# A change to a kernel

A Trainium2 kernel in Tile. Each change is traced through the code before it is run; then its result is given, and at the end why.

## The inputs

From the reference program:

~~~python
D_MODEL = 1024
BATCH = 1
SEQ = 256
DEPTH = 2
GRID_W = 64
CTX_LEN = 256
F32 = jnp.float32
EPS = 1e-6
NEG_INF = -1e30
HEAD_DIM = 64
ROPE_THETA = 10000.0
RET_HEADS = 4
RET_DK = 64
RET_DV = 128
RET_CHUNK = 128
WIN_HEADS = 8
WIN_KV_HEADS = 2
WINDOW = 128
WIN_BLOCK = 128
NA_HEADS = 8
NA_KH = 8
NA_KW = 16
NA_QCOLS = 16
NA_BAND = NA_QCOLS + NA_KW
GDN_HEADS = 4
GDN_DK = 128
GDN_DV = 128
GDN_CHUNK = 64
SHORT_CONV = 3
N_BRANCH = 4
BRANCH_W = 512
N_EXPERTS = 32
N_GROUPS = 8
EXPERTS_PER_GROUP = N_EXPERTS // N_GROUPS
TOP_K = 2
D_EXPERT = 512
MOE_BLOCK = 128
IN_NAMES = tuple(n for n, _ in IN_LAYOUT)
IN_OFFSETS = tuple(sum(w for _, w in IN_LAYOUT[:i + 1]) for i in range(len(IN_LAYOUT) - 1))
D_IN = sum(w for _, w in IN_LAYOUT)
GDN_QKV = 2 * GDN_HEADS * GDN_DK + GDN_HEADS * GDN_DV
kernel_name = 'hybrid_prefix_dit_retention_window_natten_gdn_moe'
~~~

The reference program's inputs, by name, type and shape:

~~~text
x: float32 [1, 256, 1024]
c: float32 [1, 1024]
ctx: float32 [1, 256, 1024]
c_ctx: float32 [1024]
w_mod: float32 [2, 1024, 6144]
b_mod: float32 [2, 6144]
norm1: float32 [2, 1024]
norm2: float32 [2, 1024]
w_in: float32 [2, 1024, 5904]
ret_decay: float32 [2, 2, 4]
ret_gn: float32 [2, 512]
win_qnorm: float32 [2, 64]
win_knorm: float32 [2, 64]
win_sink: float32 [2, 8]
na_qnorm: float32 [2, 64]
na_knorm: float32 [2, 64]
na_rpb: float32 [2, 8, 15, 31]
gdn_conv: float32 [2, 3, 1536]
gdn_a_log: float32 [2, 2, 4]
gdn_dt_bias: float32 [2, 2, 4]
gdn_norm: float32 [2, 128]
w_branch: float32 [2, 4, 512, 1024]
w_merge: float32 [2, 1024, 4096]
w_out: float32 [2, 1024, 1024]
w_router: float32 [1024, 32]
router_bias: float32 [32]
w_e_gate: float32 [2, 32, 1024, 512]
w_e_up: float32 [2, 32, 1024, 512]
w_e_down: float32 [2, 32, 512, 1024]
~~~

## The kernel

This version passes the check below. Parts that the changes do not touch are left out, as marked.

~~~python
import itertools
from collections import deque
from contextlib import ExitStack, contextmanager
import numpy as np
import concourse.bass as bass
from concourse import mybir
from concourse.bass import ds
F32 = mybir.dt.float32
F32R = mybir.dt.float32r
I32 = mybir.dt.int32
AF = mybir.ActivationFunctionType
OP = mybir.AluOpType
# ... lines 13 to 15 left out
D = 1024
# ... lines 17 to 21 left out
FKB, RKB, WLO = 152, 56, 32
FSEG = (16, 16, 16, 16, 8, 80)
RSEG = (16, 16, 8, 8, 8)
KB = lambda a, b: (a * 256, b * 256)
ZDENSE, ZIN, ZPRJ, ZRAW = KB(16, FKB), KB(16, 48), KB(103, FKB), KB(0, 16)
# ... lines 27 to 31 left out
ZW = (KB(16, 104), KB(16, 122))
ZMIX = (KB(104, FKB), KB(122, FKB))
ZYK = (KB(95, 103), KB(122, FKB))
# ... lines 35 to 46 left out
def shaped(v, shape):
    if len(shape) == 3:
        v = v.rearrange("p (a b) -> p a b", a=shape[1])
    elif len(shape) == 4:
        v = v.rearrange("p (a b c) -> p a b c", a=shape[1], b=shape[2])
    elif len(shape) == 5:
        v = v.rearrange("p (a b c d) -> p a b c d", a=shape[1], b=shape[2], c=shape[3])
    return v
class Arena:
    UNIT = 64
    def __init__(self, pool, segs, dt, name):
# ... lines 58 to 62 left out
        for i, (n, e) in enumerate(zip(segs, ends)):
            self.seg.append([int(e - n) // self.UNIT, int(e) // self.UNIT, None])
# ... lines 65 to 73 left out
    def alloc(self, shape, lo=0, hi=None, first=False):
        n = int(np.prod(shape[1:]))
        u = -(-n // self.UNIT)
        zone = ((lo, hi),) if isinstance(lo, int) else lo
        best = None
        for o in itertools.chain(*(range(a // self.UNIT, (self.n if b is None else b // self.UNIT) - u + 1)
                                   for a, b in zone)):
            if not any(a <= o and o + u <= b for a, b, _ in self.seg):
                continue
            m = 0
            for f in self.freed[o:o + u]:
                if f is None:
                    m = None
                    break
                m = max(m, f)
            if m is not None and (best is None or m < best[0]):
                best = (m, o)
                if m == 0 or first:
                    break
        assert best is not None, ("arena full", shape, sum(f is None for f in self.freed) * self.UNIT * 4 // 1024,
                                  len(self.live))
        o = best[1]
        for i in range(o, o + u):
            self.freed[i] = None
        a, t = next((a, t) for a, b, t in self.seg if a <= o < b)
        v = shaped(t[:, (o - a) * self.UNIT:(o - a) * self.UNIT + n], shape)
        self.live[id(v)] = (v, o, u, shape)
        return v
    def since(self, lo, n):
        return max(self.freed[lo // self.UNIT:(lo + n) // self.UNIT])
    def free(self, *views):
        for v in views:
            _, o, u, _ = self.live.pop(id(v))
            self.clock += 1
            for i in range(o, o + u):
                self.freed[i] = self.clock
class Net:
    def __init__(self, tc, ctx, a, dbg):
# ... lines 112 to 118 left out
        self.F = Arena(self.big, [k * 256 for k in FSEG], F32, "arenaF")
# ... lines 120 to 124 left out
        self.zone = ZDENSE
        self.pre = {}
        self.filler = iter(())
# ... lines 128 to 155 left out
    def consts(self):
# ... lines 157 to 190 left out
        self.xd = self.dram.tile([512, D], F32, name="xd")
# ... lines 192 to 206 left out
    def wsplit(self, src, eng=None):
# ... lines 208 to 211 left out
        for j in range(0, kk, h):
# ... lines 213 to 217 left out
            self.F.free(r)
# ... lines 219 to 221 left out
    def win_chunk(self, l, col, n, eng=None):
        if (l, col) not in self.pre:
            self.pre[l, col] = self.wsplit(self.a['w_in'][l].rearrange("(p k) n -> p k n", k=8)[:, :, col:col + n], eng)
        return self.pre.pop((l, col))
    def ahead(self, l, col, n, eng=None):
        self.pre[l, col] = self.win_chunk(l, col, n, eng)
    def mm3(self, ps, L, R, first, last):
        mm = self.nc.tensor.matmul
        mm(ps, L[0], R[0], start=first, stop=False)
        mm(ps, L[0], R[1], start=False, stop=False)
        return mm(ps, L[1], R[0], start=False, stop=last)
    def chunk(self, make, groups, reg):
        for n, (f, after) in enumerate(groups):
            ps = make()
            for k in range(8):
                m = self.mm3(ps, *f(k), k == 0, k == 7)
            with self.tc.issue_after(m.ins):
                after(ps)
            done = n == len(groups) - 1
            if done:
                self.R.free(*reg)
            yield done
    def run(self, work):
        for _ in work:
            pass
    def feed(self, n=1, whole=False):
        swap = lambda: (self.sects, self.tails)
        mine = swap()
        self.sects, self.tails = self.other
        while n > 0 or (whole and self.mid):
            done = next(self.rest, None)
            if done is None:
                break
            self.mid = not done
# ... lines 256 to 262 stand in the diff
        c0 = 2048 * r
        for j in range(4):
            b = a['b_mod'][l:l + 1, c0 + 512 * j:c0 + 512 * j + 512]
            nc.sync.dma_start(sb[32 * j:32 * j + 32], bass.AP(tensor=b.tensor, offset=b.offset, ap=[[0, 32], [1, 512]]))
# ... lines 267 to 278 stand in the diff
        if keep:
            self.mod0 = sb
        else:
            nc.sync.dma_start(self.modd[l][r], sb)
            self.F.free(sb)
        yield
    def fill(self):
        next(self.filler, None)
    def cols(self, l):
        nc = self.nc
        self.pcol = self.sm("pcol", (128, 48), 1)
        nc.sync.dma_start(self.pcol, self.a['pcol'][l])
        self.conv = self.sm("conv", (128, 12, 3), 1)
        self.tsc(self.conv.rearrange("p a b -> p (a b)"), self.pcol[:, 0:36], 0.5)
        mc = self.sm("mc", (128, 2, 2, 8), 1)
        if l:
            v = self.modd[l][0].rearrange("(w h z) (p k) -> h p w z k", w=2, h=2, k=8)
            for h in range(2):
                for s in range(2):
                    nc.sync.dma_start(mc[64 * h:64 * h + 64, s], v[h, :, :, s])
        else:
            ps = self.pst("pmc", 32).rearrange("p (k w s) -> p k w s", k=8, w=2)
            sb = self.mod0.rearrange("q (p k) -> q k p", k=8)
            for k in range(8):
                for h in range(2):
                    sel = self.ident.rearrange("p (w c) -> p w c", w=2)[:, :, 32 * h:32 * h + 2]
                    nc.tensor.matmul(ps[64 * h:64 * h + 64, k], sb[:, k], sel, start=True, stop=True)
            nc.vector.tensor_copy(mc, ps.rearrange("p k w s -> p s w k"))
            self.F.free(self.mod0)
        A = self.sm("A1", (128, 2, 8), 1)
        for s in range(2):
            self.stt(A[:, s], mc[:, 1 - s, 1], 1.0, self.pcol[:, 40:48], OP.add, OP.mult)
        self.mod1 = (A, mc)
    def rnorm(self, out, x):
        ss = self.sm("ss", (128, 2))
        self.nc.scalar.activation(out, x, AF.Square, accum_out=ss[:, 0:1])
        self.rsq(ss[:, 1:2], ss[:, 0:1], 1.0 / D, 1)
        self.tsc(out, x, ss[:, 1:2])
    def norm_x(self, x):
        nc = self.nc
        xT = self.big_(8, 512)
        for t in range(4):
            xx = x(t)
            sq = self.big_(D)
            self.rnorm(sq, xx)
            self.F.free(xx)
# ... lines 325 to 334 left out
            self.F.free(sq)
# ... lines 336 to 338 left out
    def hidden(self, l, xT):
# ... lines 340 to 355 left out
        self.F.free(xT)
    def norm_h(self, l, x, more):
# ... lines 358 to 361 left out
        with self.use(5):
            for t in range(4):
# ... lines 364 to 369 left out
                self.rsq(ss[:, 3:4], ss[:, 2:3], 1.0 / D, 1)
# ... lines 371 to 398 left out
    def step(self, new=None, first=False):
# ... lines 400 to 402 left out
        if started or (not first and hasattr(new, "__next__") and next(new, 0) is None):
            self.tails.append(new)
# ... lines 405 to 407 left out
    def projT(self, l, col, n, c0, sink, halves=False):
        w, reg = self.win_chunk(l, col, n)
        cs = [slice(m * 128, m * 128 + 128) for m in range(n // 128)]
        if halves:
            pp = [self.pdt() for _ in cs]
            for c, m in itertools.product((0, 256), range(len(pp))):
# ... lines 414 to 418 left out
            self.R.free(*reg)
            return
        self.run(self.chunk(lambda: self.pdt()[:, :512 - c0],
# ... lines 422 to 432 left out
    def use(self, bufs, *zone, first=False):
        self.sects.append((bufs, {}, zone or self.zone, first))
        yield
        for _, regions in self.sects.pop()[1].values():
            self.F.free(*regions)
    def rot(self, tag, n, bufs):
        _, rings, zone, first = self.sects[-1]
        if tag not in rings:
            rings[tag] = [0, [self.F.alloc((128, n), *zone, first=first) for _ in range(bufs)]]
# ... lines 442 to 444 left out
    def s2(self, name, shape=(128, 512)):
        return shaped(self.rot("s2", 512, self.sects[-1][0])[:, :int(np.prod(shape[1:]))], shape)
    def sm(self, name, shape, bufs=2):
# ... lines 448 to 450 left out
        return shaped(self.rot(name, n, bufs), shape)
    def big_(self, *shape):
        return self.F.alloc((128,) + shape, *self.zone)
# ... lines 454 to 471 left out
    def params(self, l):
# ... lines 473 to 490 left out
        wq, wk = prow[:, 32:96], prow[:, 96:160]
        self.tsc(wq, wq, 0.125)
# ... lines 493 to 496 left out
        for j, g in enumerate((wq, wk)):
# ... lines 498 to 519 left out
    def gdn_ab(self, l, tiles):
# ... lines 521 to 527 left out
        for n, (k, h) in enumerate(itertools.product(range(2), self.hT)):
# ... lines 529 to 599 left out
    def gdn(self, l, tiles):
# ... lines 601 to 607 left out
        def systems(hp, zone):
            with self.use(4, *zone):
                AT[hp], A[hp] = self.gdn_at(l, hp, tiles, P[hp][0])
            Y[hp] = self.gdn_inv(l, hp, AT[hp], zone)
        def solve(hp):
            self.feed(FD[l][hp], True)
            XX = self.gdn_xx(l, hp, *Y[hp])
            with self.use(4, *ZCH):
                self.gdn_lev(l, AT[hp], XX)
            self.F.free(AT[hp])
            self.nc.sync.dma_start(XX[:, 0][:, :, c2], A[hp][:, :, c2])
            return XX
        def scan(hp, XX):
            kq, kn, vn, rq, sg = P[hp]
            self.drain()
            o = self.F.alloc((128, 4, 2, 128), *ZCH, first=True)
            with self.use(4, *ZCH, first=True):
                self.gdn_scan(l, hp, tiles, kq, kn, vn, XX[:, 0], XX[:, 1], o)
            self.F.free(XX, kq, kn, vn)
            with self.use(4, *ZCH):
                self.gdn_fin(l, hp, tiles, o, rq, sg)
        proj(0)
        systems(0, ZCH)
        proj(1)
        XX = solve(0)
        systems(1, ZC2)
        scan(0, XX)
        scan(1, solve(1))
    def gdn_proj(self, l, hp, tiles):
        nc = self.nc
        c0 = 128 * tiles[0]
        zin = KB(16 + 16 * hp, 32 + 16 * hp)
        kq = self.F.alloc((128, 2, 4, 2, 128), *zin, first=True)
        kn = self.F.alloc((128, 4, 2, 128), *zin, first=True)
        vn = self.F.alloc((128, 4, 2, 128), *zin, first=True)
        rk = self.sm("rk", [128, 2, 4])
        rq = self.sm("rq", [128, 2, 4])
        ssk = self.sm("ssk", [128, 2, 4])
        ssq = self.sm("ssq", [128, 2, 4])
# ... lines 647 to 652 stand in the diff
            jk = self.sm("jk", (128, 128), 2)
            for c in range(4):
                nc.scalar.activation(jk, pt[:, c], AF.Square, accum_out=ssk[:, m, c:c + 1])
            self.rsq(rk[:, m], ssk[:, m], 1.0, 4)
            self.tt(kn[:, :, m], pt, rk[:, m][:, :, None].to_broadcast([128, 4, 128]), OP.mult)
            yield
            p2 = self.pkt("pkt2").rearrange("p (c n) -> p c n", c=4)
            for c in range(4):
                nc.tensor.transpose(p2[:, c], kn[:, c, m], self.ident)
            nc.scalar.activation(kq[:, m, :, 0], p2, AF.Copy)
# ... lines 663 to 674 stand in the diff
            for i, c in enumerate(tiles):
                nc.tensor.transpose(pt[:, i], q[:, i], self.ident)
                nc.scalar.activation(jk, pt[:, i], AF.Square, accum_out=ssq[:, m, c:c + 1])
            t0 = tiles[0]
            self.rsq(rq[:, m, t0:], ssq[:, m, t0:], 1.0, len(tiles))
            self.tsc(rq[:, m, t0:], rq[:, m, t0:], 128 ** -0.5)
        self.projT(l, OFF['gdn_k'] + 256 * hp, 256, 0, ksink, l == 1 and hp == 0)
        self.projT(l, OFF['gdn_v'] + 256 * hp, 256, 0, vsink)
        self.projT(l, OFF['gdn_q'] + 256 * hp, 256, c0, qsink)
        sg = self.dram.tile([128, 4, 256], F32, name=f"sg{l}{hp}")
        def gs(t, ps):
            g = self.s2("gsp", (128, 256))
            self.gate_sink(g, ps)
            nc.sync.dma_start(sg[:, t], g)
        self.run(self.projN(l, OFF['gdn_g'] + 256 * hp, 256, tiles, gs))
        self.drain()
        return kq, kn, vn, rq, sg
    def gdn_at(self, l, hp, tiles, kq):
        nc, G = self.nc, self.G
        AT = self.F.alloc((128, 2, 8, 128), *ZAT)
        aqd = self.dram.tile([128, 2, 8, 128], F32, name=f"aqd{l}{hp}")
        for c in range(4):
            pa = self.pst("pkk").rearrange("p (m n) -> p m n", m=2)
            for m in range(2):
                rhs = kq[:, m, c].rearrange("p a b -> p (a b)") if c in tiles else kq[:, m, c, 0]
                nc.tensor.matmul(pa[:, m, :rhs.shape[-1]], kq[:, m, c, 0], rhs, start=True, stop=True)
            pb = self.pst("pgb").rearrange("p (d m n) -> p d m n", d=2, m=2)
            dt = self.s2("dt", (128, 2, 2, 128))
            for d in range(2):
                for m in range(2):
                    s = 4 * c + 2 * hp + m
                    nc.tensor.transpose(pb[:, d, m], G['gc'][:, d, s:s + 1].to_broadcast([128, 128]), self.ident)
                    self.stt(dt[:, d, m], pb[:, d, m], G['gc'][:, d, s:s + 1],
                             self.m_slo if d == 0 else self.m_sup, OP.subtract, OP.add)
# ... lines 709 to 722 left out
    def gdn_inv(self, l, hp, AT, zone):
# ... lines 724 to 729 left out
        S, L = (self.F.alloc((128, 32, 32), *zone) for _ in range(2))
        Y, t = (self.F.alloc((128, 32, 16), *zone) for _ in range(2))
# ... lines 732 to 744 left out
        self.F.free(S, L)
        return Y, t
    def gdn_xx(self, l, hp, Y, t):
# ... lines 748 to 757 left out
        self.F.free(Y, t)
# ... lines 759 to 849 left out
                nc.tensor.matmul(pa[:, i], AQ[:, d, 2 * c + m], v1[:, i], start=True, stop=True)
                if step:
                    nc.tensor.matmul(pq[:, i], kq[:, m, c, 1], S[:, i], start=True, stop=True)
                oo = o[:, c, m]
                if (c, m) in seen:
                    self.tt(oo, oo, pa[:, i], OP.add)
                else:
                    nc.scalar.activation(oo, pa[:, i], AF.Copy)
                    seen.add((c, m))
                if step:
                    self.stt(oo, pq[:, i], G['eg'][:, d, s:s + 1], oo, OP.mult, OP.add)
            if step < 3:
                S = sn
    def gdn_fin(self, l, hp, tiles, o, rq, sg):
        nc = self.nc
        t0, nt = tiles[0], len(tiles)
        ss = self.sm("oss", [128, 3, 4, 2])
        for c in tiles:
            for m in range(2):
                jk = self.sm("jk", (128, 128), 2)
                nc.scalar.activation(jk, o[:, c, m], AF.Square, accum_out=ss[:, 0, c, m:m + 1])
        q, f, u = ss[:, 0, t0:], ss[:, 1, t0:], ss[:, 2, t0:]
        rv = rq[:, :, t0:].rearrange("p m c -> p c m")
        self.tt(u, rv, rv, OP.mult)
        self.tt(u, u, q, OP.mult)
        self.rsq(f.rearrange("p c m -> p (c m)"), u.rearrange("p c m -> p (c m)"), 1.0 / 128, 2 * nt)
        self.tt(f, f, rv, OP.mult)
        for c in tiles:
            for m in range(2):
                self.stt(o[:, c, m], o[:, c, m], ss[:, 1, c, m:m + 1], self.gnorm, OP.mult, OP.mult)
            of = o[:, c].rearrange("p m n -> p (m n)")
            g = self.s2("gld", (128, 256))
            nc.sync.dma_start(g, sg[:, c])
            self.tt(of, of, g, OP.mult, nc.gpsimd)
# ... lines 884 to 889 stand in the diff
                self.nc.tensor.transpose(pt[:, i], o[:, c, m], self.ident)
            self.yout(3, 2 * hp + m, 0, pt[:, :len(tiles)].rearrange("p c n -> p (c n)"), yo[:, m])
            yield
        self.F.free(o, yo)
    def ret_proj(self, l, tiles):
        nc = self.nc
        qkT = self.F.alloc((128, 2, 2, 512), *ZIN)
        v = self.F.alloc((128, 4, 512), *ZIN)
        sg = self.dram.tile([128, 4, 512], F32, name=f"rsg{l}")
        def qk_sink(j):
            def sink(t, ps):
                z = self.sm("zt", (128, 4, 64), 4)
                pv = ps.rearrange("p (h d) -> p h d", h=4)
                if t >= 2:
                    zz = self.s2("rzz", (128, 4, 64))
                    nc.scalar.activation(zz, pv, AF.Copy)
# ... lines 906 to 911 stand in the diff
                for m in range(2):
                    nc.tensor.transpose(pt[:, m], zf[:, m * 128:(m + 1) * 128], self.ident)
                dst = qkT[:, j, :, t * 128:(t + 1) * 128]
                if j == 0:
                    self.tsc(dst, pt, 0.125)
                else:
                    nc.vector.tensor_copy(dst, pt)
            return sink
        yield from self.projN(l, OFF['ret_q'], 256, tiles, qk_sink(0))
        yield from self.projN(l, OFF['ret_k'], 256, range(4), qk_sink(1))
        for h in range(2):
            yield from self.projN(l, OFF['ret_v'] + 256 * h, 256, range(4),
                                  lambda t, ps: nc.scalar.activation(v[:, t, 256 * h:256 * h + 256], ps, AF.Copy))
        for h in range(2):
            cs = slice(256 * h, 256 * h + 256)
            def gs(t, ps):
                g = self.s2("rgsp", (128, 256))
                self.gate_sink(g, ps)
                self.tt(g, g, self.rgn[:, cs], OP.mult, nc.gpsimd)
                nc.sync.dma_start(sg[:, t, cs], g)
            yield from self.projN(l, OFF['ret_g'] + 256 * h, 256, tiles, gs)
        self.drain()
        self.qkv = qkT, v, sg
    def ret_attn(self, l, tiles):
        nc = self.nc
        rx = self.sm("rx", (128, 3, 384), 1)
        x, pos, mneg = rx[:, 0], rx[:, 1], rx[:, 2]
        nc.gpsimd.iota(x, pattern=[[1, 384]], base=-128, channel_multiplier=-1, allow_small_or_imprecise_dtypes=True)
        self.tsc(pos, x, 0.0, op0=OP.max)
        self.tsc(mneg, x, -1.0, 0.0, OP.mult, OP.max)
        for h in range(4):
            self.step(self.ret_head(h, tiles, rx), True)
            self.feed(FT[tiles[0] // 2])
        self.drain()
        self.F.free(*self.qkv[:2])
    def ret_head(self, h, tiles, rx):
# ... lines 948 to 959 left out
        self.tt(T[:, 1], T[:, 1], e2, OP.add, nc.gpsimd)
        b = slice(64 * (h % 2), 64 * (h % 2) + 64)
        pair = h // 2
        sgl = self.s2("rsgl", (128, 4, 128))
        nc.sync.dma_start(sgl[:, tiles[0]:], sg[:, tiles[0]:, 128 * h:128 * h + 128])
        def scores(dst, jt, q0, tab):
            pq = self.pst("prs", 256)
            nc.tensor.matmul(pq, qkT[b, 1, pair, 128 * jt:128 * jt + 128], qkT[b, 0, pair, q0:q0 + 256],
                             start=True, stop=True)
            self.tt(dst[:, jt], pq, tab[:, 128 - 128 * (jt % 2):384 - 128 * (jt % 2)], OP.mult)
        sc = self.sm("rsc", (128, 4, 256), 2)
        for jt in range(4):
            scores(sc, jt, 256, T[:, 1 if jt < 2 else 0])
        if tiles[0] == 0:
            scc = self.s2("rscc", (128, 2, 256))
            for jt in range(2):
                scores(scc, jt, 0, T[:, 0])
        yield
        yn = self.sm("ryn", (128, 4, 128), 2)
        st = self.sm("rst", [128, 4, 6])
        mv = self.sm("rmv", [128, 4, 2])
        rs = self.sm("rrs", [128, 4])
        po = self.pst("pro").rearrange("p (t n) -> p t n", t=4)
        for t in tiles:
            lat = t >= 2
            js = range(4) if lat else range(2)
            src = sc if lat else scc
            for j in js:
                nc.tensor.matmul(po[:, t], src[:, j, 128 * (t % 2):128 * (t % 2) + 128],
                                 v[:, j, 128 * h:128 * h + 128], start=(j == 0), stop=(j == js[-1]))
            nc.vector.bn_stats(st[:, t], po[:, t])
            nc.vector.bn_aggr(mv[:, t], st[:, t])
        self.rsq(rs[:, tiles[0]:], mv[:, tiles[0]:, 1], 1.0, len(tiles))
# ... lines 993 to 998 stand in the diff
            nc.tensor.transpose(pt[:, i], yn[:, t], self.ident)
        self.yout(0, h, 0, pt[:, :len(tiles)].rearrange("p t n -> p (t n)"))
    def head_norm(self, ps, H, out_raw):
        nc = self.nc
        pv = self.s2("hraw", (128, H, 64))
        nc.scalar.activation(pv, ps.rearrange("p (h d) -> p h d", h=H), AF.Copy)
        sq = self.s2("hsq", (128, H, 64))
        nc.scalar.activation(sq, pv, AF.Square)
        ss = self.sm("hss", [128, 2, 4], 4)
        nc.vector.tensor_reduce(out=ss[:, 0, :H], in_=sq, axis=AX.X, op=OP.add)
        self.rsq(ss[:, 1, :H], ss[:, 0, :H], 1.0 / 64, H)
        self.tt(out_raw, pv, ss[:, 1, :H][:, :, None].to_broadcast([128, H, 64]), OP.mult)
    def stacked(self, t, pt, A=None, K=None, gain=None):
        nc = self.nc
        h = slice(0, 64), slice(64, 128)
        for e in range(2):
            own, oth = h[e], h[1 - e]
            p = pt[own]
            hi, lo = (A[own, e, :, t], A[oth, e, :, t]) if K is None else (K[0][own, e, :, t], K[1][own, :, t])
            if gain is None:
                nc.scalar.activation(hi, p, AF.Copy)
                self.tt(lo, p, asf(hi), OP.subtract)
            else:
                nc.scalar.activation(hi, p, AF.Copy, scale=gain[own])
                self.stt(lo, p, gain[own], asf(hi), OP.mult, OP.subtract)
            if K is not None:
                nc.gpsimd.tensor_copy(K[0][oth, e, :, t], asf(hi))
    def win_proj(self, l, tiles):
        nc = self.nc
        c0 = 128 * tiles[0]
        kh, kl = (self.F.alloc((128, 2, 1, 512), *ZWK) for _ in range(2))
        v = self.F.alloc((128, 4, 128), *self.zone, first=True)
        def ksink(t, ps):
# ... lines 1032 to 1041 left out
            yield
            yield
# ... lines 1044 to 1054 left out
        def qsink(A, name):
            def sink(t, ps):
# ... lines 1057 to 1063 left out
                yield
                yield
# ... lines 1066 to 1073 left out
        yield from self.projN(l, OFF['win_k'], 256, range(4), ksink)
        for g in range(2):
            A = self.F.alloc((128, 2, 2, 512 - c0), *ZWA[l][g])
            yield from self.projN(l, OFF['win_q'] + 256 * g, 256, tiles, qsink(A, f'win{g}'))
    def na_proj(self, l, tiles, half):
# ... lines 1079 to 1082 left out
        def sink(A, K, gc):
            def f(t, ps):
                z = self.sm("zt", (128, 4, 64), 4)
                self.head_norm(ps, 4, z)
                yield
                yield
# ... lines 1089 to 1095 left out
        yield from self.projN(l, OFF['na_q'] + 256 * half, 256, tiles, sink(A, None, 2))
        K = kh, kl = self.F.alloc((128, 2, 2, 512), *zk, first=True), self.F.alloc((128, 2, 512), *zl, first=True)
        yield from self.projN(l, OFF['na_k'] + 256 * half, 256, range(4), sink(None, K, 3))
        v = self.F.alloc((128, 4, 256), *self.zone, first=True)
# ... lines 1100 to 1103 left out
        yield from self.projN(l, OFF['na_v'] + 256 * half, 256, range(4), vsink)
# ... lines 1105 to 1117 left out
    def pair(self, l, win, half, st, c, c0, A, kh, kl, v):
# ... lines 1119 to 1128 left out
        for i, it in enumerate(its):
# ... lines 1130 to 1136 left out
            for e, ps in enumerate(pss):
# ... lines 1138 to 1157 left out
                P.append(p)
            yield
        PT = [self.sm(f"PT{e}", (128, 4, 2, 128), 1)[:, :nj] for e in range(2)]
        for i in range(2):
# ... lines 1162 to 1166 left out
            yield
        py = self.pst("py", 256)
# ... lines 1169 to 1174 left out
        if c and st:
            self.F.free(*((A, kh, kl, v) if half or not win else (A,)))
    def gates(self, l, tiles, i, qs):
# ... lines 1178 to 1181 left out
        for q in qs:
            wg, reg = self.wsplit(wm[:, :, i * D + q * 256:i * D + (q + 1) * 256])
# ... lines 1184 to 1188 left out
            yield from self.chunk(lambda: self.pdt("pgate")[:, :nt],
# ... lines 1190 to 1192 left out
    def ysplit(self, i, nt):
# ... lines 1194 to 1196 left out
        else:
            yr = self.big_(4, nt)
# ... lines 1199 to 1203 left out
        self.F.free(yr)
        return yh, yl
    def merge(self, l, tiles):
        nc, a = self.nc, self.a
        nt = 128 * len(tiles)
        acc = self.big_(8, nt)
        for n, i in enumerate((0, 1, 3, 2)):
            yh, yl = self.ysplit(i, nt)
            for q in range(4):
# ... lines 1213 to 1227 left out
                self.R.free(*reg)
            self.R.free(yh, yl)
        out = []
        for c in range(0, nt, 256):
# ... lines 1232 to 1235 left out
            out.append((hi, lo))
        self.F.free(acc)
        return out
    def prep2(self, l):
        nc, a = self.nc, self.a
        self.a2d = self.dram.tile([2, D], F32, name=f"a2d{l}")
# ... lines 1242 to 1246 left out
        for t, r, w in ((sc, 2, 0), (sh, 1, 1)):
            v = self.modd[l][r].rearrange("(w h z) (p k) -> w h p z k", w=2, h=2, k=8)
            for h in range(2):
                nc.sync.dma_start(t[64 * h:64 * h + 64], v[w, h, :, 0:2])
        for s in range(2):
            self.stt(sc[:, s], sc[:, s], 1.0, n2, OP.add, OP.mult)
        nc.sync.dma_start(self.a2d.rearrange("s (p k) -> p s k", k=8), sc)
        ps = self.pst("pbw")
        for k in range(8):
            nc.tensor.matmul(ps[:32, 0:2], wr[:, k], sh[:, :, k], start=(k == 0), stop=(k == 7))
        bw = self.sm("bwc", (128, 2), 1)
        nc.vector.tensor_copy(bw[:32], ps[:32, 0:2])
        pb = self.pst("pbw2")
        for s in range(2):
            nc.tensor.transpose(pb[:, 32 * s:32 * s + 32], bw[:32, s:s + 1].to_broadcast([32, 128]), self.ident[:32, :32])
        self.bw = self.sm("bw", (128, 2, 32), 1)
        nc.vector.tensor_copy(self.bw, pb[:, :64].rearrange("p (s n) -> p s n", s=2))
        self.wr = self.sm("wr", (128, 8, 32), 1)
        nc.sync.dma_start(self.wr, a['w_router'].rearrange("(k p) n -> p k n", p=128))
    def out_half(self, l, s, acc, x, rows, i0, last):
        nc, a = self.nc, self.a
        grow, A = rows
        wo = a['w_out'][l].rearrange("(k p) n -> p k n", p=128)
        xa = self.F.alloc((128, 2, D), *ZTR[l])
        ss = self.sm("ss2", (128, 2, 6))
        pl = [self.pst("plog", 32) for _ in range(2)]
        def sink(i, q, ps):
            cs = slice(q * 256, q * 256 + 256)
            tm = self.sm("otm", (128, 256), 3)
            xx = x[:, i0 + i, cs]
            self.stt(tm, ps, 0.5, grow[:, cs], OP.mult, OP.mult)
            eng = nc.vector if q == 3 and last else nc.gpsimd
            self.tt(xx, xx, tm, OP.add, eng)
# ... lines 1280 to 1285 stand in the diff
            hT = self.sm("hT2", (128, 2, 128), 3)
            nc.scalar.activation(hT, pt[:, :2], AF.Copy)
            yield
            for k in range(2):
                nc.tensor.matmul(pl[i], hT[:, k], self.wr[:, 2 * q + k], start=(q == 0 and k == 0),
                                 stop=(q == 3 and k == 1))
        for q in range(4):
            w, reg = self.wsplit(wo[:, :, q * 256:(q + 1) * 256])
            self.run(self.chunk(lambda: self.pdt("pout")[:, :256],
                                [(lambda k, i=i: ([v[:, k, 128 * i:128 * i + 128] for v in acc], w[k]),
                                  lambda ps, i=i: self.step(sink(i, q, ps))) for i in range(2)], reg))
        self.drain()
        self.F.free(grow, A)
        self.R.free(*acc)
        nc.vector.tensor_reduce(out=ss[:, :, 4], in_=ss[:, :, 0:4], axis=AX.X, op=OP.add)
        self.tsc(ss[:, :, 4], ss[:, :, 4], 1.0 / D, EPS, OP.mult, OP.add)
        self.tt(ss[:, :, 5], ss[:, :, 4], self.mhalf[:, :2], OP.pow, nc.gpsimd)
        return xa, ss, pl
    def row(self, l, stream, ch, zone=None):
        t = self.F.alloc((128, D), *(zone or self.zone))
        s = self.modd[l][ch // 2, 64 * (ch % 2) + 1 - stream:64 * (ch % 2) + 2 - stream]
        src = bass.AP(tensor=s.tensor, offset=s.offset, ap=[[0, 128], [32 * 512, 2], [1, 512]])
        self.nc.sync.dma_start(t.rearrange("p (j n) -> p j n", j=2), src)
        return t
    def dense(self, l):
        tiles = [0, 1, 2, 3] if l == 0 else [2, 3]
        nt = 128 * len(tiles)
        self.c0 = 128 * tiles[0]
        self.yd = [self.dram.tile([128, 4, nt], F32, name=f"y{i}{l}") for i in range(4)]
        self.thd = [self.dram.tile([128, 8, nt], F32, name=f"th{i}{l}") for i in range(4)]
        dense = self.use(5, *ZPRJ, first=True)
        dense.__enter__()
        self.aside = l == 0
        gates = [self.gates(l, tiles, i, range(4)) for i in range(3)]
        self.rest = itertools.chain(gates[0], gates[1], self.ret_proj(l, tiles))
        self.other = list(self.sects), []
        self.gdn(l, tiles)
        self.feed(FD[l][2])
# ... lines 1324 to 1330 stand in the diff
        self.rest = gates[2]
        with self.use(6, *ZRET):
            self.ret_attn(l, tiles)
        self.F.renew(3, F32R)
        self.feed(1 << 20)
        self.zone = ZATT
        self.yk = self.F.alloc((128, 4, nt), *ZYK[l])
        self.done = {}
        last = [self.gates(l, tiles, 3, (q,)) for q in range(4)]
        na = [self.na_proj(l, tiles, half) for half in range(2)]
        self.rest = itertools.chain(self.win_proj(l, tiles), *((na[0], na[1], *last) if l else
                                    (itertools.islice(na[0], 4), last[0], na[0], last[1], na[1], *last[2:])))
        with self.use(6, first=True):
            for name, n in zip(('win0', 'win1', 'na0', 'na1'), FG[l]):
                while name not in self.done:
                    self.feed()
                self.attn(l, tiles, name, n)
            self.drain()
        for i in FR:
            self.F.renew(i, F32)
        self.feed(1 << 20)
        for _ in self.filler:
            pass
        self.tap(f'na{l}', self.yk)
        for i, n in ((0, 'ret'), (1, 'win'), (3, 'gdn')):
            self.tap(f'{n}{l}', self.yd[i])
        self.R.free(*self.hT)
        dense.__exit__(None, None, None)
        self.aside = False
# ... lines 1360 to 1366 stand in the diff
        T = lambda shape, name: c.tile(shape, F32, name=name)
        self.iota = T([128, 256], "c_iota")
        nc.gpsimd.iota(self.iota, pattern=[[1, 256]], base=0, channel_multiplier=0, allow_small_or_imprecise_dtypes=True)
        self.slot = T([128, 16], "c_slot")
        nc.gpsimd.iota(self.slot, pattern=[[128, 16]], base=0, channel_multiplier=1, allow_small_or_imprecise_dtypes=True)
        self.desc = T([128, 32], "c_desc")
        nc.gpsimd.iota(self.desc, pattern=[[-1, 32]], base=32, channel_multiplier=0, allow_small_or_imprecise_dtypes=True)
        self.e64 = T([128, 32], "c_e64")
        nc.gpsimd.iota(self.e64, pattern=[[64, 32]], base=0, channel_multiplier=0, allow_small_or_imprecise_dtypes=True)
        self.g256 = T([128, 8], "c_g256")
        nc.gpsimd.iota(self.g256, pattern=[[256, 8]], base=0, channel_multiplier=0, allow_small_or_imprecise_dtypes=True)
        self.rb = T([128, 32], "c_rb")
    def route(self, l, tiles, acc, x, xload):
        nc = self.nc
        T = len(tiles)
        R = dict(hh=[], hl=[], pos=[self.sm(f"pos{k}", (128, T), 1) for k in range(2)],
                 w=[self.sm(f"wk{k}", (128, T), 1) for k in range(2)], oh=[], rk=[], P=None)
        self.prep2(l)
        rows = {}
        for n, i0 in enumerate(range(0, T, 2)):
            s = tiles[i0] // 2
            for i in (i0, i0 + 1):
                nc.sync.dma_start(x[:, i], xload(tiles[i]))
            A = self.F.alloc((128, D), *ZTR[l])
            v = self.a2d[1 - s:2 - s]
            rows[n] = self.row(l, s, 2, ZTR[l]), A
            nc.sync.dma_start(A, bass.AP(tensor=v.tensor, offset=v.offset, ap=[[0, 128], [1, D]]))
        for n, i0 in enumerate(range(0, T, 2)):
            s = tiles[i0] // 2
            B = self.row(l, s, 3)
            last = n == T // 2 - 1
            xa, ss, pl = self.out_half(l, s, acc[n], x, rows[n], i0, last)
            if last:
                R['first'] = self.gather0(R, T)
            chain, w = self.route_half(n, i0, s, ss, pl, R)
            if last:
# ... lines 1403 to 1405 left out
            hh, hl = (self.R.alloc((128, 2, D), 0, ZH[l][0] or WLO * 256) for _ in range(2))
            for i in range(2):
                h = xa[:, i]
                if last:
                    with self.tc.issue_after(chain):
# ... lines 1411 to 1415 left out
            R['hh'].append(hh)
            R['hl'].append(hl)
            for ks in ((slice(0, 4), slice(4, 8)) if last else (slice(0, 8),)):
                for i in range(2):
# ... lines 1420 to 1422 left out
                    self.tt(lp, hv, asf(hp), OP.subtract, nc.vector if last else nc.gpsimd)
            self.F.free(xa, B)
        R['late'] = w
        return R
    def route_half(self, n, i0, s, ss, pl, R):
# ... lines 1428 to 1463 left out
        M = S("M", 2, T, 32)
        chain = nc.vector.tensor_tensor(out=M[:, 0], in0=oh[0], in1=oh[1], op=OP.add).ins
# ... lines 1466 to 1488 left out
        R['oh'].append(oh)
        R['rk'].append(rk)
# ... lines 1491 to 1500 left out
        return chain, weights
# ... lines 1502 to 1544 left out
    def tok_rows(self, cols, T, zone, dst=None):
        nc = self.nc
        out = []
        for j, c in enumerate(cols):
# ... lines 1549 to 1551 left out
            r = dst[j] if dst else self.F.alloc((128, 128 * T), *zone)
            nc.scalar.activation(r, ps[:, :128 * T], AF.Copy)
            out.append(r)
# ... lines 1555 to 1559 left out
    def gather0(self, R, T):
# ... lines 1561 to 1565 left out
        def prod(kk, j, ts):
            hv = [[v.rearrange("q a (k p) -> q a k p", k=8) for v in R[k]] for k in ('hh', 'hl')]
            for t, h in itertools.product(ts, range(2)):
# ... lines 1569 to 1573 left out
        def part(*kks):
# ... lines 1575 to 1581 left out
            if kk == 3:
                self.R.free(OH)
# ... lines 1584 to 1588 left out
    def gather(self, R, T, pos, n):
# ... lines 1590 to 1605 left out
        self.R.free(OH)
        return XT
    def wslots(self, l):
# ... lines 1609 to 1611 left out
        self.wq = deque()
        slots = [(self.F, o) for o in range(ZW[l][0], ZW[l][1] - n + 1, n)]
        slots.sort(key=lambda v: self.F.since(v[1], n))
        for i in (3, 4):
            self.R.renew(i, F32)
        if l:
            self.R.renew(1, F32)
            slots += [(self.R, o) for o in range(ZH[l][0], ZH[l][1], n)]
        self.wreg = [(ar, ar.alloc(sh, o, o + n)) for ar, o in slots]
        once = []
        for ar, lo, hi in [(self.R, o * 256 - n, o * 256) for o in (RKB - 8, RKB)] + [(self.F, *ZRAW)]:
            v = ar.alloc(sh, lo, hi)
            self.once[id(v)] = ar
            once.append(v)
        reg = [v for _, v in self.wreg]
        late = 3 if l else 0
        self.wq += reg[:len(reg) - late] + once + reg[len(reg) - late:]
    def expert(self, l, name, e, k, half):
# ... lines 1630 to 1632 left out
        v = self.wq.popleft()
        t = shaped(v, (128, k // 2, 4096 // k))
        self.nc.sync.dma_start(t, src)
        return t, v
    def wfree(self, W):
        for _, v in W:
            if id(v) in self.once:
                ar = self.once.pop(id(v))
                ar.free(v)
# ... lines 1642 to 1644 left out
            else:
                self.wq.append(v)
# ... lines 1647 to 1652 left out
    def mlp(self, l, XT, es, rows, slotcol, parts, more=None):
# ... lines 1654 to 1669 left out
        yield
# ... lines 1671 to 1673 left out
        yield
# ... lines 1675 to 1681 left out
        yield
# ... lines 1683 to 1688 left out
        yield
        py = [self.pst("py") for _ in range(2)]
        for half in range(2):
            W = [self.expert(l, 'w_e_down', e, 4, half) for e, _ in es]
            for h in range(2):
                cs = slice(512 * h, 512 * h + 512)
                for k in range(2):
                    for j in range(len(es)):
                        self.pe(py[h][64 * j:64 * j + 64], aT[:, 2 * half + k, 64 * j:64 * j + 64],
                                W[j][0][:, k, cs], half == 0 and k == 0, half == 1 and k == 1)
            self.wfree(W)
        yh, yl = (self.R.alloc((128, D)) for _ in range(2))
        for h in range(2):
            cs = slice(512 * h, 512 * h + 512)
            nc.scalar.activation(yh[ps_, cs], py[h][ps_], AF.Copy)
            self.tt(yl[ps_, cs], py[h][ps_], asf(yh[ps_, cs]), OP.subtract)
        parts.append((OT, yh, yl))
    def combine(self, tiles, x, parts, g2, np_=128, last=False):
        nc = self.nc
        for i, t in enumerate(tiles):
            for h in range(2):
                cs = slice(512 * h, 512 * h + 512)
                ps = self.pkt("pcomb")
                q = [(OT, y) for OT, yh, yl in parts for y in (yh, yl)]
                for j, (OT, y) in enumerate(q):
                    self.pe(ps, OT[:np_, 128 * i:128 * i + 128], y[:np_, cs], j == 0, j == len(q) - 1)
                tm = self.s2("ctm")
                self.tt(tm, ps, g2[t // 2][:, cs], OP.mult)
                self.tt(x[:, i, cs], x[:, i, cs], tm, OP.add, nc.vector if last and h == 1 else nc.gpsimd)
        for p in parts:
            self.R.free(*p)
    def result(self, x):
        for t in range(2):
            self.nc.sync.dma_start(self.out[128 * t:128 * t + 128], x[:, t])
    def moe(self, l, tiles, acc, x, xload):
        nc, tc = self.nc, self.tc
        T = len(tiles)
        with self.use(2):
            R = self.route(l, tiles, acc, x, xload)
            self.wslots(l)
            XT, part, _ = R['first']
            part(0, 1)
            R['late']()
            pg = [self.sm(f"pg{k}", (128, 8, T), 1) for k in range(2)]
            for k in range(2):
                self.tt(pg[k], R['pos'][k][:, None, :].to_broadcast([128, 8, T]),
                        self.g256[:, :, None].to_broadcast([128, 8, T]), OP.subtract)
            more = lambda: part(2, 3)
            self.overflow(T, R)
        moe = self.use(4 - l)
        moe.__enter__()
        g2 = {s: self.row(l, s, 5) for s in ([0, 1] if l == 0 else [1])}
        rows = self.tok_rows(R['pos'] + R['w'], T, self.zone)
        prev = None
        parts = {}
        for p in range(17):
            cur = None
            if p < 16:
                if p and p % 2 == 0:
                    XT = self.gather(R, T, [pg[k][:, p // 2] for k in range(2)], 256)
                cur = self.mlp(l, XT, [(2 * p, 128 * (p % 2)), (2 * p + 1, 128 * (p % 2) + 64)], rows,
                               self.slot[:, p:p + 1], parts.setdefault(p // 2, []), more)
                more = None
                next(cur)
            if prev:
                next(prev)
            if cur:
                next(cur)
            if prev:
                self.run(prev)
            if cur:
                next(cur)
                if p % 2:
                    self.F.free(XT)
            if p and p % 2 == 0:
                self.combine(tiles, x, parts.pop(p // 2 - 1), g2, last=p == 16)
# ... lines 1765 to 1769 left out
        with tc.For_i(0, nblk, 1):
            ev = nc.values_load(ei[0:1, 0:1], engines=(mybir.EngineType.SP,), min_val=0, max_val=31)
            XT = self.gather(R, T, R['posv'], 64)
            v = self.wq.popleft()
# ... lines 1774 to 1776 left out
            self.run(self.mlp(l, XT, [(ev, 0)], vr + rows[2:], self.slot[:, 0:1], part))
            self.F.free(XT)
            self.wq.append(v)
# ... lines 1780 to 1787 left out
        self.F.free(*rows, *g2.values())
        self.R.free(*R['hh'], *R['hl'])
        for arena, v in self.wreg:
            arena.free(v)
# ... lines 1792 to 1794 left out
def body(tc, a, out, dbg=None):
    dbg = dbg or {}
    nc = tc.nc
    with ExitStack() as ctx:
# ... lines 1799 to 1804 left out
        def x0(t):
            v = net.big_(D)
# ... lines 1807 to 1809 left out
        net.run(net.mod(0, 0, keep=True))
# ... lines 1811 to 1818 left out
        net.zone = ZDENSE
        net.cols(1)
        net.norm_h(1, x, lambda: net.ahead(1, OFF['gdn_k'], 256))
        net.F.free(x)
# ... lines 1823 to 1859 left out
def kernel(**inputs):
# ... lines 1861 to 1870 left out
    out = nc.dram_tensor("out_0_dram", (256, D), F32, kind="ExternalOutput").ap()
# ... lines 1872 to 1874 left out
    return r.results[0]["out_0_dram"].reshape(1, 256, D)
~~~

## The check

Each version is built for the chip and then run in the instruction-level simulator with its race detector on. The run must end, and the outputs must be finite and agree with the reference within bounds. A version can fail by a data race, a semaphore race, a deadlock, NaN or inf, wrong values, a read of memory that it has not written, or a refusal by the build. The simulator fills memory that was never written with NaN and refuses most reads of bytes that still belong to an earlier tile. Tile gives a tile its slot at its first write; tiles of one tag take their slots in the order in which the code first writes them, while other ready work may be reordered; a deadlock over slots is found when the kernel is built. The race detector takes semaphore waits and drains, with what follows from them, as order. Queue order serves between TensorE's matmuls and transposes, except in the row-tile case below; on another engine it does not order a compute instruction's write after an earlier compute instruction's read, whatever the distance. It also counts as data races, when nothing orders them, two engines on one PSUM bank and 32-partition quadrant, reads included; two matmuls from different row tiles of one tiling mode into one bank and quadrant; and two Pool instructions in which different Q7 cores both read or both write the same 16 partitions, the cores being counted from each operand's start partition. A wait on an engine's compute instruction covers its earlier compute instructions. Most reads of SBUF or PSUM bytes last written under another tensor's name are refused, padding included.

## Change 1, to the kernel above

~~~diff
--- before.py
+++ after.py
@@ -256,7 +256,7 @@
             n -= 1
         self.other = swap()
         self.sects, self.tails = mine
-    def mod(self, l, r, zone=ZDENSE, keep=False):
+    def mod(self, l, r, zone=ZDENSE, keep=False, slots=None):
         nc, a = self.nc, self.a
         wm = a['w_mod'][l].rearrange("(p k) n -> p k n", k=8)
         sb = self.F.alloc((128, 512), *zone, first=True)
@@ -267,12 +267,16 @@
         for kk in range(4):
             ps = self.pkt("pmod")
             for k in range(2):
-                w = self.F.alloc((128, 4, 512), *zone)
+                v = slots.popleft() if slots else self.F.alloc((128, 2048), *zone)
+                w = shaped(v, (128, 4, 512))
                 nc.sync.dma_start(w, wm[:, 2 * kk + k, c0:c0 + 2048].rearrange("p (j n) -> p j n", j=4))
                 for j in range(4):
                     nc.tensor.matmul(ps[32 * j:32 * j + 32], self.sc[:, 2 * kk + k, :], w[:, j],
                                      start=(k == 0), stop=(k == 1))
-                self.F.free(w)
+                if slots:
+                    slots.append(v)
+                else:
+                    self.F.free(v)
             self.tt(sb, sb, ps, OP.add)
             if kk < 3:
                 yield
@@ -647,6 +651,7 @@
         def ksink(m, ps):
             kT = self.conv_silu(None, ps, 4 + 2 * hp + m, 512)
             yield
+            yield
             pt = self.pkt("pkt").rearrange("p (c n) -> p c n", c=4)
             for c in range(4):
                 nc.tensor.transpose(pt[:, c], kT[:, c * 128:(c + 1) * 128], self.ident)
@@ -663,12 +668,14 @@
         def vsink(m, ps):
             vT = self.conv_silu(None, ps, 8 + 2 * hp + m, 512)
             yield
+            yield
             pt = self.pkt("pvt").rearrange("p (c n) -> p c n", c=4)
             for c in range(4):
                 nc.tensor.transpose(pt[:, c], vT[:, c * 128:(c + 1) * 128], self.ident)
             nc.vector.tensor_copy(vn[:, :, m], pt)
         def qsink(m, ps):
             q = self.conv_silu(kq[:, m, tiles[0]:4, 1], ps, 2 * hp + m, 512 - c0)
+            yield
             yield
             pt = self.pkt("pqt").rearrange("p (c n) -> p c n", c=4)
             jk = self.sm("jk", (128, 128), 2)
@@ -884,6 +891,7 @@
         self.tails.append(self.gdn_tail(hp, tiles, o))
     def gdn_tail(self, hp, tiles, o):
         yo = self.F.alloc((128, 2, 128 * len(tiles)), *ZC2)
+        yield
         for m in range(2):
             pt = self.pst("pyt").rearrange("p (c n) -> p c n", c=4)
             for i, c in enumerate(tiles):
@@ -906,6 +914,7 @@
                     self.rope_apply(z, zz, (self.rtab[:, t - 2, 0], self.rtab[:, t - 2, 1]), 4)
                 else:
                     nc.scalar.activation(z, pv, AF.Copy)
+                yield
                 yield
                 pt = self.pkt("prt", 256).rearrange("p (m n) -> p m n", m=2)
                 zf = z.rearrange("p h d -> p (h d)")
@@ -993,6 +1002,7 @@
         for t in tiles:
             self.tsc(yn[:, t], po[:, t], mv[:, t, 0:1], rs[:, t:t + 1], OP.subtract, OP.mult)
             self.tt(yn[:, t], yn[:, t], sgl[:, t], OP.mult, nc.gpsimd)
+        yield
         yield
         pt = self.pst("pry").rearrange("p (t n) -> p t n", t=4)
         for i, t in enumerate(tiles):
@@ -1280,6 +1290,8 @@
             self.tt(xa[:, i, cs], xx, A[:, cs], OP.mult, eng)
             nc.scalar.activation(tm, xx, AF.Square, accum_out=ss[:, i, q:q + 1])
             yield
+            if not (last and q == 3):
+                yield
             pt = self.pkt("ph2").rearrange("p (k n) -> p k n", k=4)
             for k in range(2):
                 nc.tensor.transpose(pt[:, k], xa[:, i, 256 * q + 128 * k:256 * q + 128 * k + 128], self.ident)
@@ -1324,7 +1336,7 @@
         self.drain()
         self.feed(1 << 20)
         if l == 0:
-            self.filler = itertools.chain(*(self.mod(*q) for q in ((0, 1, ZPRJ), (0, 2, ZPRJ), (1, 0, ZPRJ), (1, 1, ZPRJ), (1, 2, ZPRJ))))
+            self.filler = itertools.chain(*(self.mod(*q) for q in ((0, 1, ZPRJ), (0, 2, ZPRJ), (1, 1, ZPRJ), (1, 2, ZPRJ))))
         for i in FR:
             if i != 3:
                 self.F.renew(i, F32R)
@@ -1360,7 +1372,7 @@
         self.zone = ZMIX[l]
         with self.use(1):
             acc = self.merge(l, tiles)
-        x = self.big_(len(tiles), D)
+        x = self.F.alloc((128, len(tiles), D), (FKB - 4 * len(tiles)) * 256, FKB * 256)
         return x, acc
     def moe_consts(self):
         nc, c = self.nc, self.cst
~~~

### Trace

1. The diff, in order.
 - `mod`: gains `slots=None`. The weight tile is now a (128, 2048) view `v`, reshaped to (128, 4, 512) as `w`; it comes from `slots` or the F arena and is returned to whichever supplied it.
 - `ksink`, `vsink`, `qsink`: one more `yield` between `conv_silu` and the PE transposes (PSUM `pkt`, `pvt`, `pqt`; rings of `s2`).
 - `gdn_tail`: one `yield` after `yo` is allocated in `ZC2`.
 - `ret_proj` `sink`: one more `yield` before the `prt` transposes; ring `zt`, 4 buffers.
 - `ret_head`: one more `yield` before `pry`; ring `ryn`, 2 buffers.
 - `out_half` `sink`: one more `yield` unless `last and q == 3`.
 - `dense`: the filler list loses `(1, 0, ZPRJ)`.
 - End of `dense`: `x` moves from `big_` in `ZMIX[l]` to the top 4·len(tiles) KiB of F.

2. `mod` without slots. `slots` is None, so `self.F.alloc((128, 2048), *zone)` takes 2048 elements, 32 units of 64, as (128, 4, 512) did. `shaped` with a 3-long shape rearranges "p (a b)" with a=4, giving the same bytes and the same element order for the DMA and the matmul `w[:, j]`. The free is by `id(v)`. `alloc` keys `self.live` on the returned view, and `v` is that view; freeing `w` would have missed the key, because `shaped` builds another object. `self.F.free(v)` is therefore correct.

3. Use of `slots`. The printed calls of `mod` are `net.mod(0, 0, keep=True)` and `self.mod(*q)` over the filler tuples, which have three entries each. No changed line passes `slots`, so the popleft/append branch is unused by anything the diff adds. The question this raises is what was meant to supply the block removed from the filler; step 7 takes it up.

4. GDN sinks. `kn`, `kq` and `vn` are whole arrays, not rings, and `q` is a view of `kq`, so of the transpose sources in a ring only `kT` or `vT` is exposed. Could a later `conv_silu` overwrite it during the extra step? The enclosing section is `self.use(5, *ZPRJ, first=True)`, with five `s2` buffers. How many `conv_silu` takes is left out, as is the body of `step`, so the exact reuse distance cannot be formed. `self.drain()` closes `gdn_proj` before its arrays are returned, so no later reader of `kq`, `kn` or `vn` precedes the delayed writes. The PSUM tiles are requested after the yields and so are not held longer. A residual risk on `s2` stays open.

5. The other tails.
 - `gdn_tail`: `yo` is allocated at the same stage as before and `o` is simply held. `scan(1)` begins with `self.drain()`, which finishes the tail of hp 0 before the next `o` is allocated. For hp 1 the printed `self.drain()` in `dense` follows.
 - `ret_proj`: `zt` has 4 buffers. A tile written at step n is transposed at n+2 and its slot comes round at n+4 with one `zt` per sink. That closes it.
 - `ret_head`: `yn` of head h is written in stage 1 and read in stage 3. Head h+2 takes the same slot of the two in its stage 1, which falls in the same step as stage 3 of head h. With tails advanced oldest first, the transposes are issued first and Tile orders the overwrite after them. The order is in left-out lines of `step`, so this is tight but not shown wrong. `sc` has 2 buffers and is read in stage 1 as before.
 - `out_half`: `xa` is a whole allocation. `hT2` is taken after the new yield and read one step later, so its lifetime is unchanged. Each `ps` is read before the first yield. `self.drain()` precedes `self.F.free(grow, A)`, and both the reduce over `ss` and the return of `pl` come after it. `start=(q == 0 and k == 0)` needs q order per `pl[i]`. The skipped yield makes q == 3 one step shorter. For i=0, q=2 enters two steps before q=3 and has one more stage before its final matmuls, so the q=2 matmuls still come a step earlier.

6. `x` at the top of F. For l=0 with 4 tiles the zone is (152−16)·256 to 152·256, KiB 136 to 152; `x` needs 4·1024·4 = 16384 bytes per partition, exactly 16 KiB. The last segment spans 72 to 152, so one segment holds it. For l=1 it is 8 KiB in 144 to 152. Could anything still be live there? `merge` ends with `self.F.free(acc)`, `with self.use(1)` has freed its rings, and `dense.__exit__` has freed the `ZPRJ` rings. The filler is run out by `for _ in self.filler: pass`, and each `mod` there frees `sb`. `ZYK[0]` ends at 103. Layer 1's `yk` is in 122 to 152; its release would be inside partly hidden `ysplit`, where `self.F.free(yr)` is printed. `ZW` ends at 104 and 122, below `x`. No printed line keeps the range occupied.

7. The filler. Before, it ran (0,1), (0,2), (1,0), (1,1), (1,2); after, (0,1), (0,2), (1,1), (1,2). What did the run with (1,0) write? Without `keep`, `nc.sync.dma_start(self.modd[l][r], sb)` stores 128×512 into `modd[1][0]`. The two remaining layer-1 runs store into `modd[1][1]` and `modd[1][2]`. `mod(0, 0, keep=True)` keeps its result in `self.mod0` and stores nothing in `modd`.

8. Who reads `modd[1][0]`? `body` prints `net.cols(1)` before `net.norm_h(1, ...)`. In `cols`, `if l:` holds, and `v = self.modd[l][0].rearrange(...)` with l=1 feeds `nc.sync.dma_start(mc[64 * h:64 * h + 64, s], v[h, :, :, s])`, four DMAs for h, s in 0, 1. These cover the shift and scale of the first norm of layer 1, and `A` follows from `mc[:, 1 - s, 1]`.

9. Is there another writer? `modd[l]` is indexed as `self.modd[l][ch // 2, 64 * ...]` in `row`, so it is one DRAM tensor with r as its leading index. Writes to r=1 and r=2 do not touch r=0. `row` is called with ch 2, 3 and 5, so it reads only r=1 and r=2, which stay written. The `mod` hunks add a way to run the job with borrowed slots, but no changed line in `moe`, `mlp` or `body` calls `self.mod(1, 0, ..., slots=...)`. Lines 1811 to 1818 are left out and unchanged; no printed line stores this block any more. The printed reading is that the job was removed and not placed anywhere else.

10. What the run meets. The block is DRAM that this program has never written, holding the NaN fill, and the first access is the `mc` DMA in `cols(1)`. The dependency tracker has no producer to order it after, so no wait is missed and no deadlock arises. If the read were let through, `A1`, the layer-1 hidden state and the output would become NaN; the same fault seen later. The read itself comes first and is a read of memory never written.

11. Weighing. The read of `modd[1][0]` occurs on every schedule. The `s2` and `ryn` reuse distances are only possible faults and depend on unseen lines; the top-of-arena `x` fits. The forecast is a refused read of never-written memory in `cols(1)`, with NaN as the alternative way it could be reported.

Verdict before the run: it reads memory that it has not written, or goes out of bounds (chance of passing: 5 in 100).

### Result

The version produced NaN or inf.

~~~text
NonfiniteError: modd1_118 has 1024 nan elements, 100%
~~~

## Trying a fix

Steps 7 to 10 found it: `modd1_118` is likely `modd[1]`, and 1024 is one `mc` DMA of `cols(1)`, 64·2·8 elements of block 0, all unwritten. A repair must run the `(1, 0)` job before `cols(1)`; the end of layer 0's `moe` has `self.wq` slots for it.

~~~diff
--- before.py
+++ after.py
@@ -1799,4 +1799,6 @@
             nc.vector.tensor_copy(ei[:, 0:15], e2[:, 0:15])
         self.F.free(*rows, *g2.values())
+        if l == 0:
+            self.run(self.mod(1, 0, self.zone, slots=self.wq))
         self.R.free(*R['hh'], *R['hl'])
         for arena, v in self.wreg:
~~~

The call stores all 128 rows of `modd[1][0]` before `cols(1)` reads them. `sb` needs 2 KiB, and the rows just freed left room in `self.zone`. Layer 0 has eleven F slots of 2048 elements, still held in `self.wreg`, so the queue stays non-empty. The risks are the unseen lifetime of `self.sc`, left-out lines around the final slots, and a fault in the longer tails that the NaN hid. A pass is likely. Chance of passing: 85 in 100.

The patched version passed the check.

The passing run confirms that storing block 0 before `cols(1)` cures the fault; it was not run on a chip. The removed filler entry and the longer tails stay, and the `slots` branch is now used. Given up is a filler entry's interleaving: `self.run` issues the whole job at one point. The forecast's eleven slots assume `n` is 2048, which rests on a left-out line.

## Why change 1 failed

The rule comes from the check above: memory that was never written is filled with NaN, so a block needs a store before its first read. Before the change, `(1, 0, ZPRJ)` in the filler protected the read in `cols(1)`. A chip would be harmed too (not run): the failing version leaves no printed store to this block, so layer 1 would use whatever that DRAM held as its shift and scale.

The trace in hindsight. The cause was right: steps 7 to 9 decided it. The kind of report was not: step 11 put first "a refused read of never-written memory", and the check reported NaN elements, which step 11 named only as the alternative. Among the numbers that recount correctly are the 16384 bytes for `x` and the order of the q = 2 and q = 3 matmuls. Steps 4 and 5 left the `s2` and `ryn` distances open, on left-out lines; the patched version keeps the extra yields and passes, which settles both for the check. Step 9 rested partly on left-out lines of `body`; the message confirms it.

To carry over. When a change removes a job that stores a block, list who reads that block and find the store that now comes before each read. Where the job's function also gains an optional argument, look for the new call that passes it.
